# A change to a kernel

A Trainium2 kernel in Tile. Each change is traced through the code before it is run; then its result is given, and at the end why.

## The inputs

From the reference program:

~~~python
D_MODEL = 1024
BATCH = 1
SEQ = 512
DEPTH = 1
HEAD_DIM = 64
A_Q_HEADS = 8
A_KV_HEADS = 2
A_WINDOW = 128
B_GROUPS = ((128, 1), (512, 4), (2048, 16))
B_HEADS_PER_GROUP = 8
A_WIDTH = A_Q_HEADS * HEAD_DIM
B_WIDTH = B_HEADS_PER_GROUP * HEAD_DIM
N_BRANCHES = 2
N_BUCKETS = 32
MAX_DISTANCE = 1024
REL_HEADS = A_Q_HEADS + len(B_GROUPS) * B_HEADS_PER_GROUP
PROJ_SIZES = (A_WIDTH, A_KV_HEADS * HEAD_DIM, A_KV_HEADS * HEAD_DIM,
              len(B_GROUPS) * B_WIDTH, len(B_GROUPS) * B_WIDTH, len(B_GROUPS) * B_WIDTH,
              A_WIDTH, B_WIDTH, N_BRANCHES * D_MODEL)
IN_WIDTH = sum(PROJ_SIZES)
EPS = 1e-6
NEG_INF = -1e30
DEPTH_2 = 2
D_MIX = D_MODEL
A_HEADS = 4
A_WIDTH_2 = A_HEADS * HEAD_DIM
A_CHUNK = 128
B_HEADS = 8
B_DK = 64
B_DV = 64
B_WIDTH_2 = B_HEADS * B_DV
B_CONV = 4
B_CHUNK = 64
C_HEADS = 4
C_DK = 32
C_DV = 64
C_KEY = C_HEADS * C_DK
C_WIDTH = C_HEADS * C_DV
C_RANK = 16
C_TAU = 16.0
C_CHUNK = 64
D_FF = 2816
EPS_2 = 1e-5
def setup_inputs(seed=0):
    out = dict(first_inputs(seed))
    for name, value in second_inputs(seed + 1).items():
        if name != "x":
            out[name + "_2"] = value
    return out
def setup_inputs(seed=0):
    import zlib
    import numpy as np
    out = dict(_drawn_inputs(seed))
    spreads = {}
    factors = {'norm_gain': 8.0,
     'q_norm_a': 8.0,
     'k_norm_a': 8.0,
     'q_norm_b': 8.0,
     'k_norm_b': 8.0,
     'sink_a': 8.0,
     'b_merge': 8.0,
     'sgu_ln_g_2': 8.0,
     'sgu_ln_b_2': 58.326,
     'sgu_b_2': 3.52,
     'gdn_norm_g_2': 2.719,
     'gla_gate_up_2': 3.661,
     'gla_gate_b_2': 8.0,
     'gla_norm_g_2': 5.053}
    for name, (base, spread) in spreads.items():
        noise = np.random.default_rng([zlib.crc32(name.encode()), seed]).standard_normal(out[name].shape)
        drawn = base * np.exp(spread * noise) if base else spread * noise
        out[name] = jnp.asarray(drawn.astype(out[name].dtype))
    for name, factor in factors.items():
        out[name] = (out[name] * factor).astype(out[name].dtype)
    return out
~~~

## The kernel

This version passes the check below. Parts that the changes do not touch are left out, as marked.

~~~python
import math
from contextlib import ExitStack
import numpy as np
import concourse.bass as bass
import concourse.tile as tile
from concourse import mybir
from concourse.masks import make_identity
from concourse._compat import with_exitstack
F32 = mybir.dt.float32
F32R = mybir.dt.float32r
BF16 = mybir.dt.bfloat16
AF = mybir.ActivationFunctionType
# ... lines 13 to 16 left out
T = 512
D = 1024
NT = 4
NEG = -1e30
ALPHA = (2.0 * 2) ** 0.25
# ... lines 22 to 36 left out
def _onehot():
    oh = np.zeros((64, 4, 512), np.float32)
    for g, (w, off, stride, lim, mult) in enumerate(BIAS_SPECS):
        for i in range(w + 127):
            rel = (w - 1 - i) + off
            if abs(rel) <= lim and rel % mult == 0:
                oh[int(_t5_bucket(np.array(rel * stride))), g, i] = 1.0
            else:
                oh[32, g, i] = 1.0
    return oh
# ... lines 47 to 79 left out
def build(ctx, tc, A, out, stage="all"):
    nc = tc.nc
    V, S, G, PE = nc.vector, nc.scalar, nc.gpsimd, nc.tensor
    const = ctx.enter_context(tc.tile_pool(name="const", bufs=1))
    xpool = ctx.enter_context(tc.tile_pool(name="xT", bufs=1))
    ident = const.tile([128, 128], F32, name="ident")
    make_identity(nc, ident)
    mhalf = const.tile([128, 64], F32, name="mhalf")
    G.memset(mhalf, -0.5)
    xTh = xpool.tile([128, 8, T], F32R, name="xTh")
    xTl = xpool.tile([128, 8, T], F32R, name="xTl")
    uid = [0]
    def weights(es, nst, nw, side="left"):
        return pool(es, nm("w"), side), nst, nw
    def nm(s):
        uid[0] += 1
        return f"{s}{uid[0]}"
    def pool(es, name, side="left"):
        return es.enter_context(tc.tile_pool(name=name, bufs=1, side=side, reuse_waits="tile"))
# ... lines 99 to 106 stand in the diff
        return B[name].tile([128, 512], F32, tag="bank", name=nm(name))
    def mmbank():
        return bank("mm")
    def mxbank():
        return bank("mx")
    def bcast(t, n, total_shape=None):
        return t.unsqueeze(len(t.shape)).to_broadcast(list(t.shape) + [n])
    def rows(src):
        n = src.shape[-1]
        return bass.AP(tensor=src.tensor, offset=src.offset, ap=[[0, 128], [1, n]])
    def powhalf(o, i, mul, add):
        n = o.shape[-1]
        G.tensor_scalar(out=o, in0=i, scalar1=mul, scalar2=add, op0=ALU.mult, op1=ALU.add)
        G.tensor_tensor(out=o, in0=o, in1=mhalf[:, 0:n], op=ALU.pow)
    def split(hi, lo, src, eng=None):
        S.activation(hi, src, AF.Copy)
        V.tensor_sub(lo, src, hi.bitcast(F32))
    class Piece:
        def __init__(self, src, k0, nk, c0, ncol, w=None):
            wp, nst, nw = w or WP
            self.hk = nk // 2
            self.parts = []
            for h in range(2):
                r = (k0 + h * self.hk) * 128
                st = wp.tile([128, self.hk, ncol], F32, tag="wst", name=nm("wst"), bufs=nst)
                nc.sync.dma_start(st, src[r:r + self.hk * 128, c0:c0 + ncol].rearrange("(k p) c -> p k c", p=128))
                hi = wp.tile([128, self.hk, ncol], F32R, tag="wh", name=nm("wh"), bufs=nw)
                lo = wp.tile([128, self.hk, ncol], F32R, tag="wl", name=nm("wl"), bufs=nw)
                split(hi, lo, st)
                self.parts.append((hi, lo))
        def at(self, k):
            hi, lo = self.parts[k // self.hk]
            return hi[:, k % self.hk, :], lo[:, k % self.hk, :]
    WP = weights(ctx, 2, 4)
    later = []
    def flush():
        todo = later[:]
        later.clear()
        for f in todo:
            f()
    def mm3(o, ah, al, bh, bl, start, stop):
        mm(o, al, bh, start, False)
        mm(o, ah, bl, False, False)
        mm(o, ah, bh, False, stop)
    def ws_block(src, c0, nm_, sink, nk=8, xh=None, xl=None):
        xh = xTh if xh is None else xh
        xl = xTl if xl is None else xl
        for m in range(0, nm_, 2):
            g = min(2, nm_ - m)
            pc = Piece(src, 0, nk, c0 + m * 128, g * 128)
            ps = [mmbank() for _ in range(g)]
            for kh in range(0, nk, pc.hk):
                for j in range(g):
                    for k in range(kh, kh + pc.hk):
                        wh, wl = pc.at(k)
                        mm3(ps[j], wh[:, j * 128:(j + 1) * 128], wl[:, j * 128:(j + 1) * 128],
# ... lines 163 to 166 left out
    def as_pieces(src, c0, ncol, nk=8):
        per = 4 if ncol > 256 else 8
        return [Piece(src, k1, min(per, nk - k1), c0, ncol) for k1 in range(0, nk, per)]
    def as_block(src, c0, ncol, sink, tok, nk=8, xh=None, xl=None, pcs=None):
        xh = xTh if xh is None else xh
        xl = xTl if xl is None else xl
        per = 4 if ncol > 256 else 8
        pcs = pcs or as_pieces(src, c0, ncol, nk)
        hk = pcs[0].hk
        for t0 in range(0, NT, 2):
            ps = [mmbank() for _ in range(2)]
            for kh in range(0, nk, hk):
                for j in range(2):
                    for k in range(kh, kh + hk):
                        wh, wl = pcs[k // per].at(k % per)
                        mm3(ps[j][:, 0:ncol], xh[:, k, tok(t0 + j)], xl[:, k, tok(t0 + j)], wh, wl, k == 0, k == nk - 1)
# ... lines 183 to 185 left out
    def nat(t):
        return slice(t * 128, (t + 1) * 128)
    def perm(t):
        return slice(t, T, 4)
# ... lines 190 to 192 left out
    def half_T(src, t, h):
        ps = mxbank()
        for j in range(4):
            PE.transpose(ps[:, j * 128:(j + 1) * 128], src[:, (4 * h + j) * 128:(4 * h + j + 1) * 128], ident)
        pv = ps.rearrange("p (k c) -> p k c", k=4)
        split(xTh[:, 4 * h:4 * h + 4, nat(t)], xTl[:, 4 * h:4 * h + 4, nat(t)], pv)
    def open_xr(side):
        A["xres"] = ExitStack()
        A["xr"] = pool(A["xres"], nm("xr"), side).tile([128, NT, D], F32, name=nm("xr"))
    def block1(ahead):
# ... lines 203 to 205 left out
        esw = ExitStack()
        banks(esw, mm=3, mx=4, oa=1)
        dp = ctx.enter_context(tc.tile_pool(name="b1d", bufs=1, space=DRAM))
        with tc.tile_pool(name="b1n", bufs=4, side="right", reuse_waits="tile") as np_:
            gb = np_.tile([128, D], F32, tag="gb", name="gb", bufs=1)
            nc.scalar.dma_start(gb, rows(A["norm_gain"][0]))
            for t in range(NT):
# ... lines 213 to 219 left out
                for h in range(2):
                    hc = slice(h * 512, (h + 1) * 512)
                    V.scalar_tensor_tensor(out=hn[:, hc], in0=xt[:, hc], scalar=rs, in1=gb[:, hc], op0=ALU.mult, op1=ALU.mult)
                    half_T(hn, t, h)
        first = as_pieces(w_in, 0, 512)
# ... lines 225 to 237 left out
        with tc.tile_pool(name="b1b", bufs=1, side="right", reuse_waits="tile") as bp:
            oh = bp.tile([64, 4, 512], F32, name="oh")
# ... lines 240 to 250 left out
        with tc.tile_pool(name="b1e", bufs=1, side="right", reuse_waits="tile") as ep:
# ... lines 252 to 263 left out
        qT = ap.tile([128, 4, T], F32, name="qT")
        def headnorm(ps, nh, outs=None):
# ... lines 266 to 278 left out
        def group(g):
# ... lines 280 to 289 left out
            def put_q(t, ps):
                qn = headnorm(ps, 8)
                def post():
                    tp = mxbank()
# ... lines 294 to 298 left out
            def put_k(t, ps):
                qn = headnorm(ps, 8)
                def post():
                    tp = mxbank()
# ... lines 303 to 311 left out
            def put_kva(t, ps):
                kd = ap.tile([128, 2, 2, 64], F32, tag="kd", name=nm("kd"), bufs=2)
                headnorm(ps[:, 0:128], 2, [kd[:, :, j, :] for j in range(2)])
                def post():
                    tp = mxbank()
# ... lines 317 to 349 left out
            nmx, es, ets, oacc = {}, {}, {}, {}
# ... lines 351 to 384 left out
            def chunks(t):
                lo, hi, _ = span(t)
                return (lo // 128, -(-hi // 128)) if g == 0 else (0, nchunk)
            def turn(t, p):
# ... lines 389 to 392 left out
                if nch <= 2:
                    tp = mxbank()
# ... lines 395 to 400 left out
                else:
                    for j in range(2):
                        tp = mxbank()
# ... lines 404 to 408 left out
            def values(t, p):
# ... lines 410 to 413 left out
                for j in range(2):
                    hc = ((2 * p + j) // 4) * 64 if g == 0 else (2 * p + j) * 64
# ... lines 416 to 438 left out
        for br, c0 in (("a", 5376), ("b", 5888)):
# ... lines 440 to 460 left out
        V.tensor_tensor(out=ea, in0=sinkb.unsqueeze(1).to_broadcast([128, 4, 8]), in1=mst[0], op=ALU.subtract)
# ... lines 462 to 466 left out
        mx = cp.tile([128, 4, 8], F32, name="mxall")
# ... lines 468 to 484 left out
        for br in "ab":
            yh[br] = yp.tile([128, 4, T], F32R, name=f"yh{br}")
            yl[br] = yp.tile([128, 4, T], F32R, name=f"yl{br}")
            gt = gates[br].rearrange("p k c -> p (k c)")
            S.activation(gt, gt, AF.Silu)
        def gate(br, groups):
            for p in range(4):
                y = cp.tile([128, T], F32, tag="y", name=nm("y"), bufs=3)
                for i, g in enumerate(groups):
                    cb = mxbank()
                    mm(cb, psel[:, p, :], chl[g][0], True, False)
                    mm(cb, psel[:, p, :], chl[g][1], False, True)
                    if g == 0:
                        V.tensor_mul(y, oT[g][:, p, :], cb)
                    else:
                        o = y if i == 0 else cp.tile([128, T], F32, tag="y2", name=nm("y2"), bufs=3)
# ... lines 501 to 503 left out
                        if i > 0:
                            G.tensor_tensor(out=y, in0=y, in1=o, op=ALU.add)
                G.tensor_tensor(out=y, in0=y, in1=gates[br][:, p, :], op=ALU.mult)
                split(yh[br][:, p, :], yl[br][:, p, :], y)
        gate("a", (0,))
        gate("b", (1, 2, 3))
        es3.close()
        es0.close()
        open_xr("left")
        mp = pool(es3, "b1m")
        mh = mp.tile([128, 8, T], F32R, name="mh")
        ml = mp.tile([128, 8, T], F32R, name="ml")
        sgm = {}
        def merge_gates(mg):
            for b in range(2):
                def sink(m, ps, b=b):
                    i = b * 8 + mg + m
                    s = sgm[i] = yp.tile([128, T], F32, tag="sgm", name=nm("sgm"), bufs=8)
                    S.activation(s, ps, AF.Sigmoid, bias=bm[:, i:i + 1])
                ws_block(w_in, 6400 + b * 1024 + mg * 128, 2, sink)
        def merge(mg):
            def sink_a(m, ps):
                V.tensor_mul(sgm[mg + m], sgm[mg + m], ps)
            def sink_b(m, ps):
                a, b = sgm[mg + m], sgm[8 + mg + m]
                V.tensor_mul(b, b, ps)
                G.tensor_tensor(out=a, in0=a, in1=b, op=ALU.add)
                split(mh[:, mg + m, :], ml[:, mg + m, :], a)
# ... lines 532 to 538 left out
        es2.close()
        xr = A["xr"]
        for t in range(NT):
            nc.scalar.dma_start(xr[:, t, :], A["x"][0, nat(t), :])
        nxt = ahead()
        for h in range(2):
            def sink(t, ps, h=h):
                xs = xr[:, t, h * 512:(h + 1) * 512]
                V.tensor_add(xs, xs, ps)
                def post():
                    half_T(xr[:, t, :], t, h)
                    S.activation(xs, xs, AF.Copy, scale=2 * ALPHA)
                later.append(post)
            as_block(A["w_out"][0], h * 512, 512, sink, nat, xh=mh, xl=ml)
        flush()
        es3.close()
        esw.close()
        return nxt
    def lnorm(t, po, scale, g, b, pl, done):
        xs = A["xr"][:, t, :]
        st = pl.tile([128, 4], F32, tag="lnst", name=nm("lnst"), bufs=2)
        s0, s1, nmu, rs = (st[:, i:i + 1] for i in range(4))
        hs = [slice(h * 512, (h + 1) * 512) for h in range(2)]
        for h in range(2):
            V.tensor_tensor_reduce(out=xs[:, hs[h]], in0=po(h), in1=xs[:, hs[h]], scale=scale, scalar=0.0 if h == 0 else s0,
                                   op0=ALU.add, op1=ALU.add, accum_out=s0 if h == 0 else s1)
        V.tensor_scalar(out=nmu, in0=s1, scalar1=-1.0 / D, scalar2=None, op0=ALU.mult)
        xn = pl.tile([128, D], F32, tag="lnx", name=nm("lnx"), bufs=2)
        sq = pl.tile([128, D], BF16, tag="lnq", name=nm("lnq"), bufs=1)
        S.activation(sq, xs, AF.Square, bias=nmu, accum_out=rs)
        powhalf(rs, rs, 1.0 / D, 1e-5)
        V.scalar_tensor_tensor(out=xn, in0=xs, scalar=nmu, in1=g, op0=ALU.add, op1=ALU.mult)
        for h in range(2):
            V.scalar_tensor_tensor(out=xs[:, hs[h]], in0=xn[:, hs[h]], scalar=rs, in1=b[:, hs[h]], op0=ALU.mult, op1=ALU.add)
            if done:
                done(t, h)
    def put_out(t, h):
        hc = slice(h * 512, (h + 1) * 512)
        nc.sync.dma_start(out[0, nat(t), hc], A["xr"][:, t, hc])
    def ln_rows(pl, names, l):
        o = []
        for n in names:
            r = pl.tile([128, D], F32, name=nm("lnr"))
            nc.scalar.dma_start(r, rows(A[n][l]))
            o.append(r)
        return o
    def next_tile(t, scale):
        to_T(A["xr"][:, t, :], t)
        S.activation(A["xr"][:, t, :], A["xr"][:, t, :], AF.Copy, scale=scale)
# ... lines 588 to 630 stand in the diff
            p2 = [Piece(w2, 2 * c, 2, 0, 1024, wf if c == 10 else WP) for c in cs]
            if 10 in cs and ahead:
                nxt = ahead(pre)
            nk = 2 * len(cs)
            for t in range(NT):
                pos = []
                for h in range(2):
                    po = mxbank()
                    for k in range(nk):
                        hh, hl = hs[k // 2]
                        wh, wl = p2[k // 2].at(k % 2)
                        mm3(po, hh[:, k % 2, nat(t)], hl[:, k % 2, nat(t)], wh[:, h * 512:(h + 1) * 512],
                            wl[:, h * 512:(h + 1) * 512], k == 0, k == nk - 1)
                    pos.append(po)
                    if 10 not in cs:
                        xs = xr[:, t, h * 512:(h + 1) * 512]
                        V.tensor_add(xs, xs, po)
                if 10 in cs:
                    if t > 0 and ahead:
                        next_tile(t - 1, scale)
                    lnorm(t, lambda h: pos[h], 0.5, g, b, fp, None if ahead else put_out)
        if ahead:
            next_tile(3, scale)
        esf.close()
        if not nxt or nxt[0] is not es:
            es.close()
        return nxt
    def hview(ap_, h):
        return ap_.rearrange("p (h d) -> p h d", h=h)
# ... lines 660 to 666 stand in the diff
        od = dp.tile([T, 2, 256], F32, name=nm("od"))
        xd = dp.tile([T, D], F32, name=nm("xd"))
        yd = dp.tile([T, D], F32, name=nm("yd"))
        for t in range(NT):
            nc.scalar.dma_start(xd[nat(t), :], A["xr"][:, t, :])
        A["xres"].close()
        M = pool(es0, nm("mix"))
        mk = M.tile([128, 2, 128], F32, name=nm("mk"))
        nc.scalar.dma_start(mk, A["c_masks"][:, 4:6])
        suf, mle, eye16 = mk[:, 0], mk[:, 1, 0:64], mk[:, 1, 80:96]
        even, odd, low, high = (mk[:, 1, i:i + 1] for i in range(64, 68))
        def gates_(n):
            return M.tile([128, NT, 8], F32, name=nm(n))
        beta, lg, eg, ekd, beg, gts, egq, ekl, ekh = (gates_(n) for n in ("beta", "lg", "eg", "ekd", "beg", "gts", "egq", "ekl", "ekh"))
        ekd2 = (ekl, ekh)
        esc = ExitStack()
        C = pool(esc, nm("mixc"), "right")
        es1 = ExitStack()
# ... lines 685 to 695 left out
        def put0(t, ps):
            S.activation(msc[:, t, 0:512], ps, AF.Copy)
        def put1(t, ps):
            S.activation(msc[:, t, 512:800], ps, AF.Copy)
        as_block(w, 2560, 512, put0, nat, pcs=pre)
        as_block(w, 3072, 288, put1, nat)
# ... lines 702 to 705 left out
        S.activation(beta, msc[:, :, 0:8], AF.Exp, scale=-1.0)
        V.tensor_scalar(out=beta, in0=beta, scalar1=1.0, scalar2=None, op0=ALU.add)
        V.reciprocal(beta, beta)
        zd = P1.tile([128, NT, 8], F32, name=nm("zd"))
        V.tensor_tensor(out=zd, in0=msc[:, :, 8:16], in1=dtb[:, 0:1, :].to_broadcast([128, NT, 8]), op=ALU.add)
        softplus_neg(flat(lg), flat(zd))
        V.scalar_tensor_tensor(out=flat(lg), in0=flat(zd), scalar=0.0, in1=flat(lg), op0=ALU.max, op1=ALU.add)
        V.scalar_tensor_tensor(out=lg, in0=lg, scalar=-1.0, in1=dtb[:, 1:2, :].to_broadcast([128, NT, 8]),
                               op0=ALU.mult, op1=ALU.mult)
        ps = bank("fl")
        mm(ps[:, 0:32], tri, flat(lg))
        S.activation(flat(eg), ps[:, 0:32], AF.Exp)
        ps = bank("fl")
        mm(ps[:, 0:32], suf, flat(lg))
        S.activation(flat(ekd), ps[:, 0:32], AF.Exp)
        V.tensor_mul(flat(beg), flat(beta), flat(eg))
        G.tensor_scalar(out=flat(egq), in0=flat(eg), scalar1=0.125, scalar2=None, op0=ALU.mult)
        for o, f in ((ekl, low), (ekh, high)):
            G.tensor_scalar(out=flat(o), in0=flat(ekd), scalar1=f, scalar2=None, op0=ALU.mult)
        gtv = gts.rearrange("q t (a p) -> q t a p", a=2)
        for a, cm in enumerate((ch0, ch1)):
            ps = bank("fl")
            mm(ps[:, 0:32], cm, flat(lg))
# ... lines 729 to 740 left out
        for t in range(NT):
            G.memset(qb[:, t], 0.0)
        cq, ck, cv, cr, cg = (msc[:, :, a:b] for a, b in ((16, 144), (144, 272), (272, 528), (528, 784), (784, 800)))
        def g1(n, *shape):
            return P1.tile([128, *shape], F32, name=nm("gl" + n))
        def g2(n, *shape, bufs=2):
            return P1.tile([128, *shape], F32, tag=f"gl{n}", name=nm("gl" + n), bufs=bufs)
        ps = bank("fl")
        for t in range(NT):
            PE.transpose(ps[0:16, nat(t)], cg[:, t], ident)
        glT = P1.tile([16, T], F32, name=nm("glT"))
        S.activation(glT, ps[0:16, :], AF.Copy)
        ps = bank("fl")
        for t in range(NT):
            mm(ps[:, nat(t)], glT[:, nat(t)], gup)
        la, zl = g1("la", NT, 128), g1("zl", NT, 128)
        V.tensor_tensor(out=zl, in0=ps.rearrange("p (t c) -> p t c", t=NT), in1=gbr.unsqueeze(1).to_broadcast([128, NT, 128]),
                        op=ALU.add)
        softplus_neg(flat(la), flat(zl))
        V.scalar_tensor_tensor(out=flat(la), in0=flat(zl), scalar=0.0, in1=flat(la), op0=ALU.min, op1=ALU.subtract)
        eb, ei, es = zl, g1("ei", NT, 128), g1("es", NT, 128)
        gtc = g1("gtc", NT, 2)
        ps = bank("fl")
        mm(ps, tri, flat(la))
        S.activation(flat(eb), ps, AF.Exp, scale=1.0 / 16)
        S.activation(flat(ei), ps, AF.Exp, scale=-1.0 / 16)
        ps = bank("fl")
        mm(ps, suf, flat(la))
        S.activation(flat(es), ps, AF.Exp, scale=1.0 / 16)
        ps = bank("fl")
# ... lines 771 to 773 left out
        V.scalar_tensor_tensor(out=eb, in0=eb, scalar=32 ** -0.5, in1=cq, op0=ALU.mult, op1=ALU.mult)
# ... lines 775 to 791 left out
        for t in range(NT):
            pp = bank("fl").rearrange("p (h c) -> p h c", h=4)
            mm(pp, kiT[:, t], qb[:, t])
            pt = g2("pt", 4, 128)
            V.tensor_tensor(out=pt, in0=pp, in1=tri.unsqueeze(1).to_broadcast([128, 4, 128]), op=ALU.mult)
            pk = bank("fl")
            for a in range(2):
                mm(pk[:, a * 256:(a + 1) * 256], kdm[:, t, a, :], cv[:, t])
# ... lines 800 to 802 left out
            po = bank("fl")
            for h in range(4):
                mm(po[:, h * 64:(h + 1) * 64], pt[:, h, :], cv[:, t, h * 64:(h + 1) * 64])
            for a in range(2):
                if st is not None:
                    mm(po[a * 64:(a + 1) * 64, 256:512], qdT[:, t * 128 + a * 64:t * 128 + a * 64 + 64], st)
                if 2 * t + a < 7:
                    if st is None:
                        st = kv[:, a, :]
                    else:
                        sn = g2("st", 256, bufs=3)
                        V.scalar_tensor_tensor(out=sn, in0=st, scalar=gtc[:, t, a:a + 1], in1=kv[:, a, :],
                                               op0=ALU.mult, op1=ALU.add)
                        st = sn
            S.activation(og[:, t], po[:, 0:256], AF.Copy)
            r0 = 64 if t == 0 else 0
            V.tensor_add(og[r0:128, t], og[r0:128, t], po[r0:128, 256:512])
        S.activation(cr, cr, AF.Silu)
        G.tensor_tensor(out=cr.rearrange("p t (h d) -> p t h d", h=4), in0=cr.rearrange("p t (h d) -> p t h d", h=4),
# ... lines 822 to 825 left out
        V.tensor_reduce(out=ss, in_=hview(sq, 16), axis=AX.X, op=ALU.add)
        powhalf(ss, ss, 1.0 / 64, 1e-5)
        V.tensor_tensor(out=hview(flat(og), 16), in0=hview(flat(og), 16), in1=bcast(ss, 64), op=ALU.mult)
# ... lines 829 to 832 left out
        ps = bank("fl")
        for h in range(4):
            PE.transpose(ps[:, h * 128:(h + 1) * 128], ws[:, h, :], ident)
        V.tensor_tensor(out=ws, in0=ps.rearrange("p (h c) -> p h c", h=4),
                        in1=triu.unsqueeze(1).to_broadcast([128, 4, 128]), op=ALU.mult)
        sb4 = P1.tile([4, 128], F32, name=nm("sb4"))
        nc.scalar.dma_start(sb4, A["sgu_b_2"][l])
        ps = bank("fl")
        PE.transpose(ps[:, 0:4], sb4, ident[0:4, 0:4])
        sbT = P1.tile([128, 4], F32, name=nm("sbT"))
        S.activation(sbT, ps[:, 0:4], AF.Copy)
# ... lines 844 to 847 left out
        def put_a(t, ps):
            S.activation(aa[:, t], ps, AF.Copy)
        as_block(w, 0, 512, put_a, nat)
# ... lines 851 to 859 left out
        for t in range(NT):
            V.scalar_tensor_tensor(out=av[:, t], in0=av[:, t], scalar=mv[:, t, 0:1], in1=lgr[:, 0, :], op0=ALU.subtract, op1=ALU.mult)
            V.scalar_tensor_tensor(out=av[:, t], in0=av[:, t], scalar=rs[:, t:t + 1], in1=lgr[:, 1, :], op0=ALU.mult, op1=ALU.add)
        for h in range(4):
            hc = slice(h * 64, h * 64 + 64)
            pz = bank("fl")[:, 0:256].rearrange("p (t d) -> p t d", t=NT)
            mm(pz, ws[:, h, :], av[:, :, hc])
            V.scalar_tensor_tensor(out=au[:, :, hc], in0=pz, scalar=sbT[:, h:h + 1], in1=au[:, :, hc],
                                   op0=ALU.add, op1=ALU.mult)
        nc.scalar.dma_start(od[:, 0, :].rearrange("(t p) c -> p t c", p=128), au)
        es1.close()
        cw48 = C.tile([48, 128], F32, name=nm("cw48"))
        nc.scalar.dma_start(cw48, A["gdn_conv_w_2"][l].rearrange("k (c p) -> (k c) p", p=128))
        ps = bank("fl")
        PE.transpose(ps[:, 0:48], cw48, ident[0:48, 0:48])
        cw = C.tile([128, 4, 12], F32, name=nm("cw"))
        S.activation(cw.rearrange("p k c -> p (k c)"), ps[:, 0:48], AF.Copy)
        gng2 = M.tile([128, 1], F32, name=nm("gng2"))
        for j in range(2):
            nc.scalar.dma_start(gng2[j * 64:(j + 1) * 64], A["gdn_norm_g_2"][l].unsqueeze(1))
# ... lines 880 to 887 stand in the diff
            S.activation(y, ps, AF.Copy, scale=cw[:, 3, c:c + 1])
            for k in (2, 1, 0):
                d = 3 - k
                V.scalar_tensor_tensor(out=y[:, d:T], in0=ps[:, 0:T - d], scalar=cw[:, k, c:c + 1], in1=y[:, d:T],
                                       op0=ALU.mult, op1=ALU.add)
            S.activation(y, y, AF.Silu)
            def post():
                tp = bank("fl")
                for t in range(NT):
                    PE.transpose(tp[:, nat(t)], y[:, nat(t)], ident)
                tv = tp.rearrange("a (t j d) -> a t j d", t=NT, j=2)
                if kind == 2:
                    vk[p] = C.tile([128, NT, 2, 2, 64], F32, tag="vk", name=nm("vk"), bufs=3)
                    V.tensor_tensor(out=vk[p][:, :, :, 0, :], in0=tv,
                                    in1=beta[:, :, 2 * p:2 * p + 2].unsqueeze(3).to_broadcast([128, NT, 2, 64]), op=ALU.mult)
                    return
                o = C.tile([128, NT, 2, 64], F32, tag="tk", name=nm("tk"), bufs=4)
                S.activation(o, tv, AF.Square)
                ss = C.tile([128, 8], F32, tag="css", name=nm("css"), bufs=2)
                V.tensor_reduce(out=ss, in_=o.rearrange("a t j d -> a (t j) d"), axis=AX.X, op=ALU.add)
# ... lines 908 to 912 left out
        es3 = ExitStack()
        P3 = pool(es3, nm("mixs"))
        es2 = ExitStack()
# ... lines 916 to 919 left out
        for t in range(NT):
            G.memset(mvz[:, t], 0.0)
        ms32s = [P2.tile([128, 8, 128], F32, name=nm("ms32")) for _ in range(2)]
        y32s = [P2.tile([128, 8, 128], F32, name=nm("y32")) for _ in range(2)]
        ssts = [[P3.tile([128, 128], F32, name=nm("sst")) for _ in range(2)] for _ in range(2)]
        us = [P3.tile([128, NT, 128], F32, name=nm("u")) for _ in range(2)]
        for i in range(2):
            for a in (ms32s[i], y32s[i], *ssts[i]):
                G.memset(a, 0.0)
# ... lines 929 to 932 left out
        def t3(n, tag, shape, bufs=2):
            return P3.tile(shape, F32, tag=tag, name=nm(n), bufs=bufs)
        def units(a):
            return a.rearrange("p t j d -> p (t j d)")
        wT, qT, ub, kd, PT = {}, {}, {}, {}, {}
        def heads(p):
            hs = slice(2 * p, 2 * p + 2)
            k, q, ms32, y32 = ktok[p], qtok[p], ms32s[p % 2], y32s[p % 2]
            wT[p], qT[p] = t3("wT", "wT", [128, T]), t3("qT", "qT", [128, T])
            ub[p], kd[p] = t3("ub", "ub", [128, NT, 2, 64]), t3("kd", "kd", [128, NT, 2, 2, 64])
# ... lines 943 to 948 left out
            E = PT[p] = t3("PT", "PT", [128, NT, 2, 64], 4)
            V.tensor_tensor(out=lgm, in0=overhead(mle), in1=perhead(lg), op=ALU.mult)
            ps = bank("gd")
            mm(ps, suf, units(lgm))
            S.activation(units(E), ps, AF.Exp)
            yield 1
# ... lines 955 to 959 left out
            for src in (k, bk, q):
                tp = bank("gd")
                for t in range(NT):
                    PE.transpose(tp[:, nat(t)], src[:, t].rearrange("p j d -> p (j d)"), ident)
                tv = tp.rearrange("a (n c) -> a n c", n=8)
                if src is k:
                    S.activation(kT, tp, AF.Copy)
                elif src is bk:
                    S.activation(zv[0:64, :, 0, 0, :], tv[0:64], AF.Copy)
                    V.tensor_copy(zv[64:128, :, 0, 1, :], tv[64:128])
                else:
                    S.activation(zv[0:64, :, 1, 0, :], tv[0:64], AF.Copy, scale=0.125)
                    V.tensor_scalar(out=zv[64:128, :, 1, 1, :], in0=tv[64:128], scalar1=0.125, scalar2=None, op0=ALU.mult)
                if src is k:
                    yield 1
            mw = sm("mw", 32)
            for t in range(0, NT, 2):
                kq = bank("gd").rearrange("a (t w j c) -> a t w j c", t=2, w=2, j=2)
                for i in range(2):
                    for a in range(2):
                        r = slice(64 * a, 64 * a + 64)
                        mm(kq[r, i].rearrange("a w j c -> a (w j c)"), kT[:, (t + i) * 128 + 64 * a:(t + i) * 128 + 64 * a + 64],
                           mvz[:, t + i, a].rearrange("a w j d -> a (w j d)"))
                us_ = slice(2 * t, 2 * t + 4)
                for qd_ in range(4):
                    r = slice(32 * qd_, 32 * qd_ + 32)
                    c = slice(32 * (qd_ % 2), 32 * (qd_ % 2) + 32)
                    V.tensor_tensor(out=mw[r, us_, :].rearrange("a (t j) c -> a t j c", j=2), in0=kq[r, :, 0, :, c],
                                    in1=E[r, t:t + 2, :, c], op=ALU.mult)
                for qd_ in (0, 2):
                    r = slice(32 * qd_, 32 * qd_ + 32)
                    r2 = slice(32 * qd_ + 32, 32 * qd_ + 64)
# ... lines 992 to 994 left out
            yield 1
            mc = sm("mc", 16)
            V.tensor_scalar(out=mc, in0=mw[:, :, 0:16], scalar1=even, scalar2=None, op0=ALU.mult)
            V.scalar_tensor_tensor(out=mc, in0=mw[:, :, 16:32], scalar=odd, in1=mc, op0=ALU.mult, op1=ALU.add)
            ms16 = sm("ms16", 32)
            G.memset(ms16[:, :, 0:16], 0.0)
            G.tensor_scalar(out=ms16[:, :, 16:32], in0=mw[:, :, 16:32], scalar1=even, scalar2=None, op0=ALU.mult)
            yc = sm("yc", 16)
            G.tensor_copy(yc, eye16.unsqueeze(1).to_broadcast([128, 8, 16]))
            tmp = sm("ytmp", 16)
            vks = vk[p]
            G.tensor_tensor(out=vks[:, :, :, 1, :], in0=k, in1=perhead(beg), op=ALU.mult)
            G.tensor_tensor(out=q, in0=q, in1=perhead(egq), op=ALU.mult)
            for a in range(2):
                G.tensor_tensor(out=kd[p][:, :, a], in0=k, in1=perhead(ekd2[a]), op=ALU.mult)
            for m0 in range(0, 15, 4):
                ms = range(m0, min(15, m0 + 4))
                gps = bank("gd")
                gv = {m: gps[:, (m - m0) * 128:(m - m0 + 1) * 128].rearrange("a (h s) -> a h s", h=8) for m in ms}
                for m in ms:
                    mm(gv[m], gth[:, m, :], mc)
                yield 1
                for m in ms:
# ... lines 1018 to 1021 left out
                    yield 1
# ... lines 1023 to 1027 left out
            pv = bank("gd")[:, 0:256].rearrange("a (h c) -> a h c", h=8)
            for u in range(8):
                for qd_ in range(4):
                    r = slice(32 * qd_, 32 * qd_ + 32)
                    mm(pv[r, u, :], ms16[r, u, :], tw[r, u, :])
            fw = sm("fw", 32)
            S.activation(fw, pv, AF.Copy)
            yield 1
            pv = bank("gd")[:, 0:256].rearrange("a (h c) -> a h c", h=8)
            for u in range(8):
                for qd_ in range(4):
                    r = slice(32 * qd_, 32 * qd_ + 32)
                    mm(pv[r, u, :], fw[r, u, :], yw[r, u, :])
            for qd_ in range(4):
                r = slice(32 * qd_, 32 * qd_ + 32)
                V.tensor_tensor(out=y32[r, :, r], in0=yw[r], in1=pv[r], op=ALU.subtract)
            yield 1
# ... lines 1045 to 1047 left out
            for lhs, rhs, o in ((y32, fs, vs), (ms32, vs, fs), (y32, fs, None)):
                for hh in range(2):
                    pv = bank("gd")
                    for i in range(4):
                        u = hh * 4 + i
                        mm(pv[:, i * 128:(i + 1) * 128], lhs[:, u, :], rhs[:, u].rearrange("a w d -> a (w d)"))
                    h4 = slice(hh * 4, hh * 4 + 4)
                    if o is not None:
                        S.activation(o[:, h4].rearrange("a u w d -> a (u w d)"), pv, AF.Copy)
                    else:
                        pw = pv.rearrange("a (u w d) -> a u w d", u=4, w=2)
                        for wi, dst_ in ((1, wk), (0, ub[p])):
                            V.tensor_tensor(out=dst_[:, 2 * hh:2 * hh + 2].rearrange("a t j d -> a (t j) d"),
                                            in0=vs[:, h4, wi, :], in1=pw[:, :, wi, :], op=ALU.subtract)
                    yield 1
            for src, dst_ in ((wk, wT[p]), (q, qT[p])):
                tp = bank("gd")
                for t in range(NT):
# ... lines 1066 to 1078 stand in the diff
                ps = bank("gd")
                ubt = ub[p][r, t].rearrange("a j d -> a (j d)")
                if n == 0:
                    V.tensor_copy(u[r, t], ubt)
# ... lines 1083 to 1089 stand in the diff
                    for j in range(2):
                        q = slice(64 * j, 64 * j + 64)
                        pq = ps[q, 128 + 64 * j:192 + 64 * j]
                        if n > 0:
                            V.scalar_tensor_tensor(out=sn[q, q], in0=so[q, q], scalar=gtv[q, t, a, p:p + 1], in1=pq,
                                                   op0=ALU.mult, op1=ALU.add)
                        else:
# ... lines 1097 to 1105 stand in the diff
            powhalf(ss, ss, 1.0 / 64, 1e-5)
            V.tensor_tensor(out=o.rearrange("a t j d -> a (t j) d"), in0=po.rearrange("a (u d) -> a u d", d=64),
# ... lines 1108 to 1119 stand in the diff
                for g_ in list(gens):
                    if next(g_, 0) == 0:
                        gens.remove(g_)
                n += 1
                if fill is not None and n % every == 0:
                    next(fill, 0)
                if n % 3 == 2:
                    flush()
            for _ in fill or ():
                pass
            flush()
        def qkvz(kinds, m0, m1):
            for kind in kinds:
                ws_block(w, (512, 1024, 1536, 2048)[kind] + m0 * 128, m1 - m0,
                         lambda m, ps, kind=kind: put_qkv(kind, m0 + m, ps))
        wo = A["w_out_2"][l]
        def wout(ks, pcs, t, h):
            po = mmbank()
            hc = slice(h * 512, (h + 1) * 512)
            for k in ks:
                wh, wl = pcs[k - k % 2].at(k % 2)
                mm3(po, xTh[:, k, nat(t)], xTl[:, k, nat(t)], wh[:, hc], wl[:, hc], k == ks[0], k == ks[-1])
            return po
        def pieces(ks):
            return {k: Piece(wo, k, 2, 0, 1024) for k in ks[::2]}
        def ac():
            for t in range(NT):
                oa = C.tile([128, 4, 128], F32, tag="cy", name=nm("oa"), bufs=3)
                nc.scalar.dma_start(oa.rearrange("p k c -> p (k c)"), od[nat(t)].rearrange("t a c -> t (a c)"))
                ps = mmbank()
                for i in range(4):
                    PE.transpose(ps[:, i * 128:(i + 1) * 128], oa[:, i], ident)
                pv = ps.rearrange("p (k c) -> p k c", k=4)
                for i, k in ((0, 0), (2, 6)):
                    split(xTh[:, k:k + 2, nat(t)], xTl[:, k:k + 2, nat(t)], pv[:, i:i + 2])
                yield 1
            ks = (0, 1, 6, 7)
            pcs = pieces(ks)
# ... lines 1158 to 1166 stand in the diff
        qkvz((1, 0, 2), 2, 4)
        qkvz((3,), 0, 4)
# ... lines 1169 to 1205 stand in the diff
    order = [(f"{n}{l}", l) for l in range(2) for n in "fmg"]
    opens = {"f": lambda l, *a: open_ffn(l, "ffn1", *a), "g": lambda l, *a: open_ffn(l, "ffn2", *a),
             "m": lambda l, *a: as_pieces(A["w_in_2"][l], 2560, 512)}
    runs = {"f": lambda l, *a: ffn(l, "ffn1", "ln1", *a), "g": lambda l, *a: ffn(l, "ffn2", "ln3", *a), "m": mixer}
    def opener(i):
        return lambda *a: opens[order[i][0][0]](order[i][1], *a)
    pre = block1(opener(0))
    for i, (name, l) in enumerate(order):
        if name == stage or i == len(order) - 1:
            runs[name[0]](l, pre)
            break
        pre = runs[name[0]](l, pre, opener(i + 1), ALPHA if order[i + 1][0][0] == "m" else 2 * ALPHA)
    A["xres"].close()
@with_exitstack
def blocks_kernel(ctx: ExitStack, tc: tile.TileContext, args, out):
    build(ctx, tc, args, out)
# ... lines 1222 to 1226 left out
def kernel(**inputs):
# ... lines 1228 to 1231 left out
    for name in _INS + list(CONSTS):
        a = np.ascontiguousarray(CONSTS[name] if name in CONSTS else inputs[name])
        arrays[f"in_{name}_dram"] = a
        args[name] = nc.dram_tensor(f"in_{name}_dram", a.shape, mybir.dt.from_np(a.dtype), kind="ExternalInput").ap()
    out = nc.dram_tensor("out_0_dram", (1, T, D), F32, kind="ExternalOutput").ap()
# ... lines 1237 to 1240 left out
~~~

## The check

Each version is built for the chip and then run in the instruction-level simulator with its race detector on. The run must end, and the outputs must be finite and agree with the reference within bounds. A version can fail by a data race, a semaphore race, a deadlock, NaN or inf, wrong values, a read of memory that it has not written, or a refusal by the build. The simulator fills memory that was never written with NaN and refuses most reads of bytes that still belong to an earlier tile. Tile gives a tile its slot at its first write; tiles of one tag take their slots in the order in which the code first writes them, while other ready work may be reordered; a deadlock over slots is found when the kernel is built.

## Change 1, to the kernel above

~~~diff
--- before.py
+++ after.py
@@ -99,8 +99,9 @@
     def mm(o, a, b, start=True, stop=True):
         PE.matmul(o, a, b, start=start, stop=stop)
     B = {}
-    def banks(es, **n):
-        B.clear()
+    def banks(es, keep=(), **n):
+        for name in [k for k in B if k not in keep]:
+            del B[name]
         for name, bufs in n.items():
             B[name] = es.enter_context(tc.tile_pool(name=nm("ps" + name), bufs=bufs, space=PSUM, reuse_waits="tile"))
     def bank(name):
@@ -588,43 +589,49 @@
     def open_ffn(l, f, pre=None):
         es, w = pre[0:2] if pre else (ExitStack(), None)
         w = w or weights(es, 3, 5, "right")
-        return es, w, [Piece(A[f"{f}_{n}_2"][l], 0, 8, 0, 256, wp) for n, wp in (("w1", w), ("w3", WP if pre else w))]
+        return es, w, [Piece(A[f"{f}_{n}_2"][l], 0, 8, 0, 256, wp) for n, wp in (("w1", w), ("w3", WP if pre else w))], []
+    def hidden_tiles(pre):
+        return tuple(pre[1][0].tile([128, 2, T], F32R, tag=n, name=nm(n), bufs=3) for n in ("hh", "hl"))
+    def prod(o, pc, j, n0, n1):
+        for k in range(8):
+            wh, wl = pc.at(k)
+            mm3(o, wh[:, j * 128:(j + 1) * 128], wl[:, j * 128:(j + 1) * 128], xTh[:, k, n0:n1],
+                xTl[:, k, n0:n1], k == 0, k == 7)
+    def act(pre, pa, pb, oh, ol, shape):
+        sa = pre[1][0].tile([128, T], F32, tag="sa", name=nm("sa"), bufs=2).rearrange(*shape[0], **shape[1])
+        S.activation(sa, pa, AF.Silu)
+        V.tensor_mul(sa, sa, pb)
+        split(oh, ol, sa)
+    def hidden_half(pre, n0):
+        if not pre[3]:
+            pre[3].extend(hidden_tiles(pre))
+        hh, hl = pre[3]
+        ab = [mmbank().rearrange("p (j n) -> p j n", j=2) for _ in range(2)]
+        for i in range(2):
+            for j in range(2):
+                prod(ab[i][:, j, :], pre[2][i], j, n0, n0 + 256)
+        act(pre, ab[0], ab[1], hh[:, :, n0:n0 + 256], hl[:, :, n0:n0 + 256], (("p (j n) -> p j n",), {"j": 2}))
     def ffn(l, f, ln, pre, ahead=None, scale=None):
         w1, w3, w2 = (A[f"{f}_{w}_2"][l] for w in ("w1", "w3", "w2"))
         xr = A["xr"]
-        es, wf, first = pre
+        es, wf = pre[0:2]
         nxt = None
         esf = ExitStack()
         banks(esf, mm=3, mx=5)
         fp = pool(esf, nm("ffn"), "right")
         g, b = ln_rows(fp, (ln + "_g_2", ln + "_b_2"), l)
         def hidden(c):
-            pcs = first if c == 0 else [Piece(w, 0, 8, c * 256, 256, wf) for w in (w1, w3)]
-            hh = fp.tile([128, 2, T], F32R, tag="hh", name=nm("hh"), bufs=3)
-            hl = fp.tile([128, 2, T], F32R, tag="hl", name=nm("hl"), bufs=3)
-            def prod(o, pc, j, n0, n1):
-                for k in range(8):
-                    wh, wl = pc.at(k)
-                    mm3(o, wh[:, j * 128:(j + 1) * 128], wl[:, j * 128:(j + 1) * 128], xTh[:, k, n0:n1],
-                        xTl[:, k, n0:n1], k == 0, k == 7)
-            def act(pa, pb, oh, ol, shape):
-                sa = fp.tile([128, T], F32, tag="sa", name=nm("sa"), bufs=2).rearrange(*shape[0], **shape[1])
-                S.activation(sa, pa, AF.Silu)
-                V.tensor_mul(sa, sa, pb)
-                split(oh, ol, sa)
             if c == 0:
-                for n0 in (0, 256):
-                    ab = [mmbank().rearrange("p (j n) -> p j n", j=2) for _ in range(2)]
-                    for i in range(2):
-                        for j in range(2):
-                            prod(ab[i][:, j, :], pcs[i], j, n0, n0 + 256)
-                    act(ab[0], ab[1], hh[:, :, n0:n0 + 256], hl[:, :, n0:n0 + 256], (("p (j n) -> p j n",), {"j": 2}))
-            else:
-                for j in range(2):
-                    ab = [mmbank() for _ in range(2)]
-                    for i in range(2):
-                        prod(ab[i], pcs[i], j, 0, T)
-                    act(ab[0], ab[1], hh[:, j, :], hl[:, j, :], (("p n -> p n",), {}))
+                for n0 in (256,) if pre[3] else (0, 256):
+                    hidden_half(pre, n0)
+                return pre[3]
+            pcs = [Piece(w, 0, 8, c * 256, 256, wf) for w in (w1, w3)]
+            hh, hl = hidden_tiles(pre)
+            for j in range(2):
+                ab = [mmbank() for _ in range(2)]
+                for i in range(2):
+                    prod(ab[i], pcs[i], j, 0, T)
+                act(pre, ab[0], ab[1], hh[:, j, :], hl[:, j, :], (("p n -> p n",), {}))
             return hh, hl
         for cs in ((0,), (1, 2), (3, 4), (5, 6), (7, 8), (9, 10)):
             hs = [hidden(c) for c in cs]
@@ -660,7 +667,9 @@
     def mixer(l, pre, ahead=None, scale=None):
         w = A["w_in_2"][l]
         esw = ExitStack()
-        banks(esw, mm=3, gd=3, fl=2)
+        esg = ExitStack()
+        banks(esw, mm=3)
+        banks(esg, ("mm",), gd=3, fl=2)
         B["mx"] = B["fl"]
         es0 = ExitStack()
         dp = es0.enter_context(tc.tile_pool(name=nm("mixd"), bufs=1, space=DRAM))
@@ -880,8 +889,9 @@
         qtok, ktok, vk, zs = {}, {}, {}, {}
         def put_qkv(kind, p, ps):
             if kind == 3:
-                zs[p] = M.tile([128, T], F32, name=nm("zs"))
-                S.activation(zs[p], ps, AF.Silu)
+                if p % 2 == 0:
+                    zs[p // 2] = M.tile([128, 2, T], F32, name=nm("zs"))
+                S.activation(zs[p // 2][:, p % 2], ps, AF.Silu)
                 return
             c = kind * 4 + p
             y = C.tile([128, T], F32, tag="cy", name=nm("cy"), bufs=3)
@@ -1066,13 +1076,18 @@
                     PE.transpose(tp[:, nat(t)], src[:, t].rearrange("a j d -> a (j d)"), ident)
                 S.activation(dst_, tp, AF.Copy)
                 yield 1
+        pos = {}
         def scan(p):
             sst, u = ssts[p % 2], us[p % 2]
-            po = bank("fl")
             for t in range(NT):
                 G.memset(u[64:128, t], 0.0)
             for n in range(8):
                 t, a = n // 2, n % 2
+                if n % 4 == 0 and p % 2 == 0:
+                    pos[p // 2] = bank("fl")
+                po = pos[p // 2]
+                c0 = (p % 2) * 256 + (t % 2) * 128
+                first, last = p % 2 == 0 and n % 4 < 2, p % 2 == 1 and n % 4 > 1
                 r = slice(64 * a, 64 * a + 64)
                 tk = slice(64 * n, 64 * n + 64)
                 so, sn = sst[n % 2], sst[(n + 1) % 2]
@@ -1083,7 +1098,7 @@
                 else:
                     mm(ps[r, 0:128], wT[p][:, tk], so)
                     V.tensor_tensor(out=u[r, t], in0=ubt, in1=ps[r, 0:128], op=ALU.subtract)
-                    mm(po[r, nat(t)], qT[p][:, tk], so, n == 1, False)
+                    mm(po[r, c0:c0 + 128], qT[p][:, tk], so, first, False)
                 yield 1
                 if n < 7:
                     mm(ps[:, 128:256], kd[p][:, t, a].rearrange("a j d -> a (j d)"), u[:, t])
@@ -1097,9 +1112,13 @@
                             V.tensor_copy(sn[q, q], pq)
                 for j in range(2):
                     c = slice(64 * j, 64 * j + 64)
-                    mm(po[r, t * 128 + 64 * j:t * 128 + 64 * j + 64], PT[p][r, t, j, :], u[r, t, c], n == 0 and j == 0, n >= 6 and j == 1)
+                    mm(po[r, c0 + 64 * j:c0 + 64 * j + 64], PT[p][r, t, j, :], u[r, t, c], first and n == 0 and j == 0, last and j == 1)
                 yield 1
-            o = t3("o", "o", [128, NT, 2, 64])
+                if n % 4 == 3 and p % 2 == 1:
+                    outputs(p // 2, t // 2)
+        def outputs(b, h):
+            po = pos[b]
+            o = t3("o", "o", [128, 4, 2, 64])
             S.activation(units(o), po, AF.Square)
             ss = t3("oss", "oss", [128, 8])
             V.tensor_reduce(out=ss, in_=o.rearrange("a t j d -> a (t j) d"), axis=AX.X, op=ALU.add)
@@ -1108,12 +1127,15 @@
                             in1=bcast(ss, 64), op=ALU.mult)
             def post():
                 tp = bank("fl")
-                for t in range(NT):
-                    PE.transpose(tp[:, nat(t)], o[:, t].rearrange("a j d -> a (j d)"), ident)
-                V.scalar_tensor_tensor(out=zs[p], in0=tp, scalar=gng2, in1=zs[p], op0=ALU.mult, op1=ALU.mult)
-                split(xTh[:, 2 + p, :], xTl[:, 2 + p, :], zs[p])
+                for i in range(4):
+                    PE.transpose(tp[:, nat(i)], o[:, i].rearrange("a j d -> a (j d)"), ident)
+                hc = slice(h * 256, h * 256 + 256)
+                z = zs[b][:, :, hc]
+                V.scalar_tensor_tensor(out=z, in0=tp.rearrange("a (w c) -> a w c", w=2), scalar=gng2, in1=z,
+                                       op0=ALU.mult, op1=ALU.mult)
+                ks = slice(2 + 2 * b, 4 + 2 * b)
+                split(xTh[:, ks, hc], xTl[:, ks, hc], z)
             later.append(post)
-            yield 1
         def weave(*gens, fill=None, every=1):
             gens, n = list(gens), 0
             while gens:
@@ -1158,9 +1180,11 @@
             for t in range(NT):
                 for h in range(2):
                     po = wout(ks, pcs, t, h)
+                    hc = slice(h * 512, (h + 1) * 512)
                     ya = C.tile([128, 512], F32, tag="cy", name=nm("ya"), bufs=3)
-                    S.activation(ya, po, AF.Copy)
-                    nc.scalar.dma_start(yd[nat(t), h * 512:(h + 1) * 512], ya)
+                    nc.scalar.dma_start(ya, xd[nat(t), hc])
+                    V.tensor_add(ya, ya, po)
+                    nc.scalar.dma_start(yd[nat(t), hc], ya)
                     yield 1
         qkvz((1, 0, 2), 0, 2)
         weave(heads(0), heads(1))
@@ -1169,37 +1193,41 @@
         weave(heads(2), heads(3), scan(0), scan(1), fill=ac(), every=3)
         es2.close()
         esc.close()
+        esg.close()
+        banks(esg, ("mm",), gd=2, fl=2, mx=1)
         open_xr("right")
         xr = A["xr"]
         es4 = ExitStack()
         P4 = pool(es4, nm("mixo"))
         for t in range(NT):
-            nc.scalar.dma_start(xr[:, t, :], xd[nat(t), :])
-            ya = P4.tile([128, D], F32, tag="lnx", name=nm("ya"), bufs=2)
-            nc.scalar.dma_start(ya, yd[nat(t), :])
-            G.tensor_tensor(out=xr[:, t, :], in0=xr[:, t, :], in1=ya, op=ALU.add)
+            nc.scalar.dma_start(xr[:, t, :], yd[nat(t), :])
         g, b = ln_rows(P4, ("ln2_g_2", "ln2_b_2"), l)
+        pcs = pieces((2, 3))
         def pairs01():
-            pcs = pieces((2, 3))
-            for t in range(NT):
+            for t in range(2):
                 for h in range(2):
                     po = wout((2, 3), pcs, t, h)
                     xs = xr[:, t, h * 512:(h + 1) * 512]
                     V.tensor_add(xs, xs, po)
                     yield 1
         weave(scan(2), scan(3), fill=pairs01(), every=3)
-        pcs = pieces((4, 5))
+        pcs.update(pieces((4, 5)))
         nxt = ahead() if ahead else None
         for t in range(NT):
-            pos = [wout((4, 5), pcs, t, h) for h in range(2)]
+            po = [wout((4, 5) if t < 2 else (2, 3, 4, 5), pcs, t, h) for h in range(2)]
             if t > 0 and ahead:
                 next_tile(t - 1, scale)
-            lnorm(t, lambda h: pos[h], 1.0, g, b, P4, None if ahead else put_out)
+            lnorm(t, lambda h: po[h], 1.0, g, b, P4, None if ahead else put_out)
+            if t == 2 and ahead:
+                if t == 1:
+                    next_tile(1, scale)
+                hidden_half(nxt, 0)
         if ahead:
             next_tile(3, scale)
         es4.close()
         es3.close()
         es0.close()
+        esg.close()
         esw.close()
         return nxt
     A = dict(A)
~~~

### Trace

1. Hunks, in the diff's order.
 - `banks` gains `keep`: entries of `B` outside `keep` are deleted. Touches PSUM pools.
 - `open_ffn` returns a fourth item `[]`. `hidden_tiles` and `act` allocate tags `hh`, `hl` (3 bufs each) and `sa` (2 bufs) from `pre[1][0]`, the weight pool, where they came from `fp`. `hidden_half` makes half of hidden chunk 0.
 - `mixer` opens `mm=3` on `esw`, and `gd=3, fl=2` on `esg`.
 - `zs` becomes two tiles `[128, 2, T]` instead of four `[128, T]`.
 - `scan` shares one `fl` bank per pair of heads and per half of the tokens, held in `pos`. `outputs(b, h)` evacuates it.
 - `ac` adds `xd` into `ya` before the store to `yd`.
 - The tail reopens PSUM as `gd=2, fl=2, mx=1`, loads `xr` from `yd`, accumulates k 2..5 in one bank for t = 2, 3, and calls `hidden_half(nxt, 0)` at t = 2.

2. PSUM banks. At the start, 3 + 3 + 2 = 8. After `esg.close()` and `banks(esg, ("mm",), gd=2, fl=2, mx=1)`, 3 + 2 + 2 + 1 = 8. The Trainium skill's PSUM page gives 8 banks per partition, so both fit. `B["mx"] = B["fl"]` is deleted by the second call, since only `mm` is kept, and the new `mx` replaces it. `ffn` calls `banks(esf, mm=3, mx=5)` after both stacks have closed. This closes.

3. `ac` and `yd`. `ya` is written whole by the DMA from `xd`, then `V.tensor_add(ya, ya, po)` reads SBUF and one PSUM operand, which is legal for VectorE. All eight blocks (t, h) of `yd` are stored, and `weave` drains `fill`, so `xr[:, t, :]` from `yd[nat(t), :]` reads written DRAM. `xr` now holds x plus the k 0, 1, 6, 7 part, the same sum as before. This closes.

4. Tail, k ranges. `pairs01` adds k 2, 3 for t = 0, 1, and the last loop uses (4, 5) for those and (2, 3, 4, 5) for t = 2, 3. `pcs[k - k % 2]` needs keys 2 and 4, and `pcs.update(pieces((4, 5)))` supplies the second. Live `wh` tiles in `WP`: each `Piece` takes 2 and two pieces take 4, and `nw` is 4. `ahead()` has no `pre` here, so both its pieces go to its own pool, 4 of 5 slots. This closes.

5. Does `hidden_half(nxt, 0)` at t = 2 read finished `xTh`? It reads columns 0:256, tiles 0 and 1. `next_tile(0)` is called at t = 1 and `next_tile(1)` at t = 2 before `lnorm(2)`. The inner `if t == 1` is dead but not needed. `wout` at t = 3 reads columns 384:512, which only `next_tile(3)` later overwrites. This closes.

6. Where do `hh`, `hl` and `sa` now live, and what is open then? `nxt = ahead()` opens `weights(es, 3, 5, "right")` before `es4`, `es3` and `es0` close. Those tags belong to that pool. Bytes per partition:
 - `xTh`, `xTl`: 2 x 16,384 = 32,768.
 - `WP`: (2 + 4 + 4) x 4,096 = 40,960.
 - `M`: `mk` 1,024, nine gates 1,152, `zs` 8,192, in all 10,368 from printed lines.
 - `P3`: `wT`, `qT`, `ub`, `o` at 4,096 each, `kd` 8,192, `PT` 8,192, `us` 4,096, `ssts` 2,048, `oss` 64: 38,976.
 - `P4`: `lnx` 8,192, `lnq` 2,048, two `lnr` 8,192, `lnst` 64 (slots padded to 32 bytes): 18,496.
 - `xr`: 16,384.
 - Weight pool of `nxt`: 13 x 4,096 = 53,248.
 - `ident`, `mhalf`: 768.
 The sum is 211,968.

7. The Trainium skill's SBUF page gives about 208 KiB usable on trn2. The earlier version's printed tiles stay about 900 bytes under that, which agrees with its passing. Left-out constants can only add. The change adds `hh` 3 x 4,096, `hl` 3 x 4,096 and `sa` 2 x 2,048, in all 28,672, giving 240,640. That is also over the full 224 KiB (229,376).

8. Does something shrink to pay for it? `ya` leaves `P4`, but it shared tag `lnx`, whose two 4,096-byte slots `lnorm` still uses. `zs` is 2 x 4,096 instead of 4 x 2,048. `o` keeps 2,048 bytes a slot. The saving in `fp` is in `ffn`, when `P3`, `P4` and `M` are already gone. Counting only the tiles written inside the mixer (one `hh`, one `hl`, one `sa`: 10,240) still gives 222,208 against about 212,800. The suspicion stands: the mixer's tail does not fit.

9. Accumulation flags in `scan`. For p even, n = 0 starts rows 0:64 with the first `PT` matmul, n = 1 starts rows 64:128, and n = 4, 5 start the second bank. p odd never starts; it writes columns 256:512, whose bits the even head's start cleared. The PSUM page says a start clears the whole bank on the written quadrants, and rows 0:64 and 64:128 are separate quadrants. The even generator comes first in each round. The flags close.

10. Which bank does `outputs` read? The call stands after `yield 1`, and `outputs` takes `po = pos[b]`. In `weave(..., scan(0), scan(1), ...)` both yield twice per n. After both yield at the end of n = 3, the next round resumes `scan(0)` first: it enters n = 4, sets `pos[0] = bank("fl")`, and issues one matmul into rows 0:64, columns 0:128. Only then does `scan(1)` resume and call `outputs(0, 0)`, which finds the new bank in `pos[0]`.

11. `S.activation(units(o), po, AF.Square)` then reads 128 x 512 of a bank of which this tile has written only 64 x 128. The rest was never written by this tile, and the first half's sums are never read. This is a second fault, certain in the traced order, showing at run time as a read of unwritten bytes or another tile's bytes. The h = 1 call is sound, since nothing reassigns `pos[0]` after n = 4.

12. `post` in `outputs`: `tp` holds two heads by 256 tokens, and `z` is `zs[b][:, :, hc]`. Both `zs` halves are written by `qkvz((3,), 0, 4)` before the scans. Shapes agree.

13. Weighing. The space overrun is met at build time, before any instruction runs: 28,672 bytes are added to a point whose printed tiles leave about 1 KiB. The misdirected `pos[b]` read would be met only if the build accepted the kernel. The forecast is a refusal for lack of SBUF space, with the unwritten PSUM read next in line.

Verdict before the run: the build refuses it (chance of passing: 2 in 100).

### Result

The version was refused by the build.

~~~text
ValueError: Not enough space for pool "w1851" with 80 kb per partition, max_allocated=0 in MemoryType.SB. There was 52.8125 kb per partition left
  Pool allocated at kernel.py:98
  line 1266, in kernel: blocks_kernel(tc, args, out)
~~~

## Trying a fix

Steps 6 to 8 found it: pool "w1851" asks 80 kb, its 13 x 4,096 bytes plus 28,672 for `hh`, `hl`, `sa`, against 52.8125 kb left beside `P3` and `P4`. Steps 10 and 11 found the hidden late `pos[b]` read. Both are mended.

~~~diff
--- before.py
+++ after.py
@@ -1114,7 +1114,7 @@
                     c = slice(64 * j, 64 * j + 64)
                     mm(po[r, c0 + 64 * j:c0 + 64 * j + 64], PT[p][r, t, j, :], u[r, t, c], first and n == 0 and j == 0, last and j == 1)
-                yield 1
                 if n % 4 == 3 and p % 2 == 1:
                     outputs(p // 2, t // 2)
+                yield 1
         def outputs(b, h):
             po = pos[b]
@@ -1199,8 +1199,6 @@
         xr = A["xr"]
         es4 = ExitStack()
-        P4 = pool(es4, nm("mixo"))
         for t in range(NT):
             nc.scalar.dma_start(xr[:, t, :], yd[nat(t), :])
-        g, b = ln_rows(P4, ("ln2_g_2", "ln2_b_2"), l)
         pcs = pieces((2, 3))
         def pairs01():
@@ -1212,4 +1210,7 @@
                     yield 1
         weave(scan(2), scan(3), fill=pairs01(), every=3)
+        es3.close()
+        P4 = pool(es4, nm("mixo"))
+        g, b = ln_rows(P4, ("ln2_g_2", "ln2_b_2"), l)
         pcs.update(pieces((4, 5)))
         nxt = ahead() if ahead else None
@@ -1226,5 +1227,4 @@
             next_tile(3, scale)
         es4.close()
-        es3.close()
         es0.close()
         esg.close()
~~~

After `weave` flushes, nothing uses `P3`; closing it before `P4` and `ahead()` open returns 38,976 bytes. That leaves 93,056 for the 81,920 asked. `outputs` now runs before the even scan replaces `pos[b]`, and after both heads' matmuls of n = 3. The `fl` banks still turn over in two slots. The risks are left-out lines that use `P3` later, and faults in `hidden_half` that the refusal hid. A pass is more likely than not. Chance of passing: 76 in 100.

The patched version passed the check.

The run confirms that the patched version builds and passes, though it was not run on a chip. It cures both faults for the check, but tests neither hunk alone, so the `outputs` move is not proven by itself. It gives up issuing the `ln_rows` loads before the last `weave`. The forecast's "both heads' matmuls" is false: each `scan(p)` handles two heads, so there are four.

## Why change 1 failed

The deciding rule comes from the build message: a pool's whole size per partition, all buffers of all its tags, must fit in what is left when it is placed. Before the change the tags `hh`, `hl` and `sa` stood in `fp`, opened in `ffn` after the mixer's pools had closed.

The second fault has its own rule: a generator that reads a shared entry such as `pos[b]` after a `yield` sees what the other generator stored meanwhile. Formerly `po` was local to each `scan`.

On a chip. The build refuses this version, so no program exists and nothing reaches a chip.

The trace in hindsight. The forecast of a refusal for lack of space was right. Steps 6 to 8 decided it. Step 6 is false in "10,368 from printed lines": `gng2`, `M.tile([128, 1], F32`, is printed too, with a slot padded to 32 bytes, so 10,400. The slack that the message shows is 832 bytes where step 7 had about 900 from printed tiles. The second fault, steps 10 and 11, holds on the code, but no run showed it, since the build stopped first; in the patched version `outputs` runs before that `yield`. Steps 1, 9 ("the even head's start") and 12 miscount heads: `heads(p)` takes `slice(2 * p, 2 * p + 2)`, so each p is two heads, and the shared bank and `tp` hold four heads by 256 tokens, not two; the shapes still agree. The refusal settled nothing on the accumulation flags of step 9; the patched version keeps them and passes.

To carry over. When a change moves tiles into another pool, add all buffers of the moved tags to that pool's size and test the sum where each instance of the pool is opened, with the pools open there, not only where the tiles are used.
